# A change to a kernel

A Trainium2 kernel in raw Bass. Each change is traced through the code before it is run; then its result is given, and at the end why.

## The inputs

From the reference program:

~~~python
D_MODEL = 2048
BATCH = 1
SEQ = 256
DEPTH = 2
N_MIXERS = 2
RMS_EPS = 1e-6
LN_EPS = 1e-5
CONV_WIDTH = 31
DA_HEADS = 8
DA_HEAD_DIM = D_MODEL // (2 * DA_HEADS)
DA_V_DIM = 2 * DA_HEAD_DIM
ROPE_THETA = 500000.0
ROT_DIM = DA_HEAD_DIM // 4
Q_BLOCK = 128
D_FF = 5504
FFN_CONV_WIDTH = 3
N_CONF = (DEPTH + 1) // 2
N_ATTN = DEPTH // 2
kernel_name = "hybrid_conformer_diffattn_convffn"
_drawn_inputs = setup_inputs
def setup_inputs(seed: int = 0) -> dict:
    key = jax.random.key(seed)
    ks = jax.random.split(key, 32)
    f32 = jnp.float32
    D, F = D_MODEL, D_FF
    def nrm(k, shape, scale):
        return jax.random.normal(k, shape, f32) * scale
    x = jax.random.normal(ks[0], (BATCH, SEQ, D), f32)
    positions = jnp.broadcast_to(jnp.arange(SEQ, dtype=jnp.int32)[None, :], (BATCH, SEQ))
    return {
        "x": x,
        "positions": positions,
        "norm_mix": 1.0 + nrm(ks[1], (DEPTH, D), 0.01),
        "norm_ffn": 1.0 + nrm(ks[2], (DEPTH, D), 0.01),
        "norm_final": 1.0 + nrm(ks[3], (D,), 0.01),
        "conv_w_in": nrm(ks[4], (N_CONF, D, 2 * D), D ** -0.5),
        "conv_b_in": nrm(ks[5], (N_CONF, 2 * D), 0.01),
        "conv_dw": nrm(ks[6], (N_CONF, CONV_WIDTH, D), CONV_WIDTH ** -0.5),
        "conv_dw_b": nrm(ks[7], (N_CONF, D), 0.01),
        "conv_ln_g": 1.0 + nrm(ks[8], (N_CONF, D), 0.01),
        "conv_ln_b": nrm(ks[9], (N_CONF, D), 0.01),
        "conv_w_out": nrm(ks[10], (N_CONF, D, D), D ** -0.5),
        "conv_b_out": nrm(ks[11], (N_CONF, D), 0.01),
        "attn_w_qkv": nrm(ks[12], (N_ATTN, D, 2 * DA_HEADS * DA_HEAD_DIM * 2 + DA_HEADS * DA_V_DIM), D ** -0.5),
        "attn_lq1": nrm(ks[13], (N_ATTN, DA_HEAD_DIM), 0.1),
        "attn_lk1": nrm(ks[14], (N_ATTN, DA_HEAD_DIM), 0.1),
        "attn_lq2": nrm(ks[15], (N_ATTN, DA_HEAD_DIM), 0.1),
        "attn_lk2": nrm(ks[16], (N_ATTN, DA_HEAD_DIM), 0.1),
        "attn_subln_g": 1.0 + nrm(ks[17], (N_ATTN, DA_V_DIM), 0.01),
        "attn_w_o": nrm(ks[18], (N_ATTN, DA_HEADS * DA_V_DIM, D), (DA_HEADS * DA_V_DIM) ** -0.5),
        "ffn_w_gate": nrm(ks[19], (DEPTH, D, F), D ** -0.5),
        "ffn_w_up": nrm(ks[20], (DEPTH, D, F), D ** -0.5),
        "ffn_dw": nrm(ks[21], (DEPTH, FFN_CONV_WIDTH, F), FFN_CONV_WIDTH ** -0.5),
        "ffn_dw_b": nrm(ks[22], (DEPTH, F), 0.01),
        "ffn_w_down": nrm(ks[23], (DEPTH, F, D), F ** -0.5),
    }
def setup_inputs(seed=0):
    import zlib
    import numpy as np
    out = dict(_drawn_inputs(seed))
    spreads = {}
    factors = {'norm_mix': 5.653,
     'norm_ffn': 6.009,
     'norm_final': 34.613,
     'conv_b_in': 5.719,
     'conv_ln_g': 5.95,
     'conv_ln_b': 5.543,
     'conv_b_out': 9.286,
     'attn_lq1': 64.0,
     'attn_lk1': 51.52,
     'attn_subln_g': 64.0,
     'ffn_dw_b': 8.0,
     'conv_dw_b': 6.0,
     'attn_lq2': 5.556,
     'attn_lk2': 6.058}
    for name, (base, spread) in spreads.items():
        noise = np.random.default_rng([zlib.crc32(name.encode()), seed]).standard_normal(out[name].shape)
        drawn = base * np.exp(spread * noise) if base else spread * noise
        out[name] = __import__('jax').numpy.asarray(drawn.astype(out[name].dtype))
    for name, factor in factors.items():
        out[name] = (out[name] * factor).astype(out[name].dtype)
    return out
~~~

## The kernel

This version passes the check below. Parts that the changes do not touch are left out, as marked.

~~~python
from contextlib import ExitStack
import numpy as np
import concourse.bass as bass
from concourse import mybir
P = 128
F32 = mybir.dt.float32
F32R = mybir.dt.float32r
I32 = mybir.dt.int32
ALU = mybir.AluOpType
ACT = mybir.ActivationFunctionType
AX = mybir.AxisListType
HEADS = 8
# ... lines 13 to 19 left out
BLOCK_TILES = 16
# ... lines 21 to 32 left out
class Steps:
    def __init__(self, engine, sem):
        self.engine, self.sem, self.base, self.i, self.per, self.k = engine, sem, 0, 0, 0, 0
    def turn(self, i, per):
        self.i, self.per, self.k = i, per, 0
    def done(self, turns=1):
# ... lines 39 to 41 left out
    def mark(self, instruction):
        instruction.then_inc(self.sem, 1)
# ... lines 44 to 47 left out
    def wait(self, k=None):
        self.engine.wait_ge(self.sem, self.value(self.k if k is None else k))
def trunk(nc, x_in, positions, norm_mix, norm_ffn, norm_final, conv_w_in, conv_b_in, conv_dw, conv_dw_b,
          conv_ln_g, conv_ln_b, conv_w_out, conv_b_out, attn_w_qkv, attn_lq1, attn_lk1, attn_lq2, attn_lk2,
          attn_subln_g, attn_w_o, ffn_w_gate, ffn_w_up, ffn_dw, ffn_dw_b, ffn_w_down, rope_rows, out):
    _, T, D = x_in.shape
    F = ffn_w_gate.shape[2]
    TAPS = conv_dw.shape[1]
    FTAPS = ffn_dw.shape[1]
    KD, KF, TB = D // P, F // P, T // P
    PAD, FPAD = TAPS - 1, FTAPS - 1
    SCALE = float(P) ** -0.5
    ROT = 32
    assert T == 256 and TB == 2 and KD == 16 and D == HEADS * 2 * P and F % P == 0 and KF % 2 == 1
    DOWN = [min(BLOCK_TILES, KF - k) for k in range(0, KF, BLOCK_TILES)]
    ND = len(DOWN)
    assert ND == 3
    B, C = {}, {}
    blocks = chunks = 0
    for name, nb, ncks in [("conv_in", 2 * KD, 2 * KD), ("conv_out", KD, KD), ("up0", 2 * KF, 2 * KF),
                           ("down0", ND * KD, KD), ("qk", 2 * KD, 2 * KD), ("v", KD, KD), ("wo", KD, KD),
                           ("up1", 2 * KF, 2 * KF), ("down1", ND * KD, KD)]:
        B[name], C[name] = blocks, chunks
        blocks, chunks = blocks + nb, chunks + ncks
    PE_TAPS = TAPS // 2
    AHEAD = TAPS - 4
# ... lines 74 to 76 left out
    for name, count in [("up0", 2 * KF), ("qk", 2 * KD), ("v", KD), ("up1", 2 * KF)]:
        CORR[name], n = n, n + count
    GATE = {"up0": 0, "up1": KF}
    ACTED = {"up0": KD, "up1": KD + KF}
    BATCH = 4
    OPER, n = {}, 0
    for name, count in [("norm", KD // BATCH), ("conv_out", KD), ("up0", KF), ("down0", KD), ("attn", KD),
                        ("wo", KD), ("up1", KF)]:
        OPER[name], n = n, n + count
    OPER["end"] = n
    SQ = {name: n * KD for n, name in enumerate(["input", "conv_out", "down0", "wo", "down1"])}
    SQA = {name: 2 + n * (KD + 1) for n, name in enumerate(SQ)}
    STAT = {name: n for n, name in enumerate(SQ)}
    with ExitStack() as ctx:
        def sb(name, shape, dt=F32, stack=ctx):
            return stack.enter_context(nc.sbuf_tensor("sb_" + name, shape, dt))
        def sem(name):
            return ctx.enter_context(nc.semaphore(name))
        stage = sb("stage", [P, STAGES, BLOCK_TILES * P])
# ... lines 96 to 102 stand in the diff
        rms_t = sb("rms_t", [P, T])
        sq_sum = sb("sq_sum", [P, T])
        square = sb("square", [P, 2, T])
        corr = sb("corr", [P, BANKS, T])
# ... lines 107 to 110 left out
        par_d = sb("par_d", [P, 7 * KD])
        par_c = sb("par_c", [P, 4 * KD + 2])
        par_f = sb("par_f", [P, 2, 4 * KF])
        subln = sb("subln", [P, 2])
        rope_c = sb("rope_c", [ROT, 2])
        cos_t = sb("cos_t", [ROT, T])
# ... lines 117 to 127 stand in the diff
        x_rows = sb("x_rows", [P, TB, D], stack=start_mem)
        rows_d = sb("rows_d", [7 * KD, P], stack=start_mem)
        rows_c = sb("rows_c", [4 * KD + 2, P], stack=start_mem)
        rows_f = sb("rows_f", [2 * KF, FTAPS + 1, P], stack=start_mem)
        rows_t = sb("rows_t", [TAPS, D], stack=start_mem)
        pos_i = sb("pos_i", [ROT, T], I32, stack=start_mem)
        turns_2pi = sb("turns_2pi", [ROT, T], stack=start_mem)
        lam_rows = sb("lam_rows", [P, 4, P], stack=start_mem)
        lam_prod = sb("lam_prod", [P, 2, P], stack=start_mem)
        lam_sum = sb("lam_sum", [P, 2], stack=start_mem)
# ... lines 138 to 148 stand in the diff
        heads_op = sb("heads_op", [P, KD, 2 * T], F32R, stack=attn_mem)
        probs_t = sb("probs_t", [P, HEADS, 3 * P], stack=attn_mem)
        qk_t = sb("qk_t", [P, 4, T], stack=attn_mem)
        rot = sb("rot", [ROT, 2, T], stack=attn_mem)
# ... lines 153 to 163 left out
        v_feat = sb("v_feat", [P, 4, T], stack=attn_mem)
        v_tok = sb("v_tok", [P, 2, TB, 2 * P], stack=attn_mem)
        o_sq = sb("o_sq", [P, 2, 2 * T], stack=attn_mem)
        o_sum = sb("o_sum", [P, 2, T], stack=attn_mem)
# ... lines 168 to 177 stand in the diff
        landed = [sem(f"landed{s}") for s in range(STAGES)]
        x_loaded = [sem(f"x_loaded{h}") for h in range(2)]
        par_d_loaded, par_c_loaded, par_f_loaded, rope_loaded, lam_loaded, stored = map(
            sem, ["par_d_loaded", "par_c_loaded", "par_f_loaded", "rope_loaded", "lam_loaded", "stored"])
        hi_ready, lo_ready, pieces_done = map(sem, ["hi_ready", "lo_ready", "pieces_done"])
        evacuated = sem("evacuated")
        corr_ready = sem("corr_ready")
        gate_ready, gate_acted = sem("gate_ready"), sem("gate_acted")
        value_ready, operand_hi, operand_ready = map(sem, ["value_ready", "operand_hi", "operand_ready"])
        squared, sq_added = sem("squared"), sem("sq_added")
        stat_ready, root_ready, rms_ready = map(sem, ["stat_ready", "root_ready", "rms_ready"])
        consts_ready = sem("consts_ready")
        par_turned, par_kept = sem("par_turned"), sem("par_kept")
        x_turned, x_kept, x_scaled = map(sem, ["x_turned", "x_kept", "x_scaled"])
        diag_ready, last_gated, last_taps, first_conv, shift_ready, deviated, dev_squared, dev_added, ln_ready, ln_root, ln_scaled, ln_silu = map(
            sem, ["diag_ready", "last_gated", "last_taps", "first_conv", "shift_ready", "deviated", "dev_squared", "dev_added", "ln_ready", "ln_root", "ln_scaled",
                  "ln_silu"])
        qk_ready, scored, biased, exped, prob_ready, prob_turned, prob_kept = map(
            sem, ["qk_ready", "scored", "biased", "exped", "prob_ready", "prob_turned", "prob_kept"])
        v_ready, v_turned, v_kept, o_ready, o_squared, o_summed, o_stat, o_root, o_normed = map(
            sem, ["v_ready", "v_turned", "v_kept", "o_ready", "o_squared", "o_summed", "o_stat", "o_root",
# ... lines 199 to 205 stand in the diff
        w_in_v, w_out_v, w_qkv_v, w_o_v = map(tiled, (conv_w_in[0], conv_w_out[0], attn_w_qkv[0], attn_w_o[0]))
        gate_v, up_v, down_v = ([tiled(w[l]) for l in range(2)] for w in (ffn_w_gate, ffn_w_up, ffn_w_down))
        block = ctx.enter_context(nc.Block())
        @block.sync
        def _(sp):
            def load(i, n, view, k0, tiles, chunk, before="split"):
                per, first = n
                if before == "split":
                    sp.wait_ge(lo_ready, 2 * per * i + 2 * (first - STAGES) + 2 - SPLIT0)
                elif before == "used":
                    sp.wait_ge(pieces_done, 2 * per * i + 2 * (first - STAGES) + 2)
                slot = first % STAGES
                sp.dma_start(stage[:, slot, 0:tiles * P].rearrange("p (k n) -> p k n", n=P),
# ... lines 219 to 230 left out
            def up(base, layer):
                with sp.Fori(0, KF // 2) as i:
                    up_turn(i, base, layer)
                up_turn(KF // 2, base, layer, 1)
            def down(base, layer):
                with sp.Fori(0, KD // 4) as i:
                    for j in range(4):
                        for q in range(ND):
                            load(i, (4 * ND, base + ND * j + q), down_v[layer], BLOCK_TILES * q, DOWN[q], 4 * i + j)
            half = D // 2
            for h in range(2):
                for b in range(TB):
                    sp.dma_start(x_rows[:, b, h * half:(h + 1) * half],
                                 x_in[0].rearrange("(b p) d -> b p d", p=P)[b][:, h * half:(h + 1) * half]
                                 ).then_inc(x_loaded[h], 16)
            conv_in_turn(0, None)
            for layer in range(2):
                sp.dma_start(rows_f[layer * KF:(layer + 1) * KF, 0:FTAPS, :],
                             ffn_dw[layer].rearrange("k (c p) -> c k p", p=P)).then_inc(par_f_loaded, 16)
                sp.dma_start(rows_f[layer * KF:(layer + 1) * KF, FTAPS, :],
                             ffn_dw_b[layer].rearrange("(c p) -> c p", p=P)).then_inc(par_f_loaded, 16)
            with sp.Fori(1, KD // 2) as i:
                conv_in_turn(i)
            plain(0, B["conv_out"], w_out_v, "used")
            with sp.Fori(1, KD // 4) as i:
                plain(i, B["conv_out"], w_out_v)
            up(B["up0"], 0)
            down(B["down0"], 0)
            with sp.Fori(0, HEADS) as i:
                for j in range(4):
                    load(i, (4, B["qk"] + j), w_qkv_v, 0, KD, 2 * i + j % 2 + j // 2 * KD)
            with sp.Fori(0, KD // 4) as i:
                for j in range(4):
                    load(i, (4, B["v"] + j), w_qkv_v, 0, KD, 4 * i + j + 2 * KD)
            with sp.Fori(0, KD // 4) as i:
                plain(i, B["wo"], w_o_v)
# ... lines 267 to 276 stand in the diff
            nc.gpsimd.memset(mask[:, :, :], 0.0).then_inc(consts_ready, 1)
            nc.gpsimd.memset(ones[:, :], 1.0).then_inc(consts_ready, 1)
            pool.wait_ge(consts_ready, 3)
            nc.gpsimd.affine_select(out=ident[:, :], in_=ident[:, :], compare_op=ALU.not_equal, fill=1.0, base=0,
# ... lines 281 to 293 left out
            own.mark(nc.gpsimd.tensor_scalar(ang[:, :], quot[:, :], rope_c[:, 0:1], None, ALU.mult))
            own.wait()
            for s in SCALES:
                own.mark(nc.gpsimd.tensor_scalar(quot[:, :], ang[:, :], float(2.0 ** -s / (2 * np.pi)), MAGIC,
                                                 ALU.mult, ALU.add))
# ... lines 299 to 301 left out
                for c in two_pi_pieces(s, PIECE_COUNT):
                    own.mark(nc.gpsimd.tensor_scalar(turns_2pi[:, :], quot[:, :], -c, None, ALU.mult))
# ... lines 304 to 309 left out
            nc.gpsimd.tensor_scalar(quot[:, :], ang[:, :], -1.0, None, ALU.mult).then_inc(angle_ready, 1)
            own.done()
        @block.scalar
        def _(act):
# ... lines 314 to 324 left out
            for n, v in enumerate((attn_lq1, attn_lq2, attn_lk1, attn_lk2)):
                act.dma_start(lam_rows[:, n, :], v[0:1, :].to_broadcast([P, P])).then_inc(lam_loaded, 16)
# ... lines 327 to 330 left out
            def hi(i, n, h, tiles=BLOCK_TILES, free=True):
# ... lines 332 to 337 left out
                nc.scalar.activation(w_hi[:, (2 * first + h) % PIECES, 0:size],
                                     stage[:, first % STAGES, off:off + size], ACT.Copy).then_inc(hi_ready, 1)
            def copy_corr(i, base_block, block_n, chunk_n, corr_n):
                act.wait_ge(pieces_done, 2 * 4 * i + 2 * (base_block + block_n) + 2)
                nc.scalar.activation(corr[:, chunk_n % BANKS, :], acc[:, chunk_n % BANKS, T:2 * T],
                                     ACT.Copy).then_inc(corr_ready, 1)
            def operand(i, dst, src, scale, oper):
                nc.scalar.activation(dst, src, ACT.Copy, scale=scale).then_inc(operand_hi, 1)
            def rms_root(n):
                act.wait_ge(stat_ready, n + 1)
                nc.scalar.activation(rms_t[:, :], aux[:, 3, T:2 * T], ACT.Sqrt, bias=const[:, 0:1],
                                     scale=1.0 / D).then_inc(root_ready, 1)
            act.wait_ge(par_kept, 1)
            with act.Fori(0, KD // BANKS) as i:
                for j in range(BANKS):
                    c = BANKS * i + j
                    act.wait_ge(x_kept, BANKS * i + j + 1)
                    act.wait_ge(sq_added, SQA["input"] - 1 + BANKS * i + j)
                    nc.scalar.activation(square[:, j % 2, :], resid[:, c, :], ACT.Square).then_inc(squared, 1)
                    nc.scalar.activation(x_op[:, c, :], resid[:, c, :], ACT.Copy,
                                         scale=par_d[:, bass.ds(c, 1)]).then_inc(x_scaled, 1)
            act.wait_ge(lam_summed, 1)
            nc.scalar.activation(lam_exp[:, :], lam_sum[:, :], ACT.Exp).then_inc(lam_exped, 1)
            def dev_square(c, j):
                act.wait_ge(deviated, c + 1)
                act.wait_ge(dev_added, c + 1)
                nc.scalar.activation(dev_sq[:, j, :], conv[:, c, :], ACT.Square).then_inc(dev_squared, 1)
            def conv_in_turn(i, first):
                for e in range(2):
                    if not first:
                        dev_square(2 * i + e - 2, e)
                    elif e == 0:
                        rms_root(STAT["input"])
                    act.wait_ge(evacuated, 4 * i + 2 * e + 2 + BANKS)
                    nc.scalar.activation(acted[:, e, :], scaled[:, 1, :], ACT.Sigmoid,
                                         bias=par_d[:, bass.ds(6 * KD + 2 * i + e, 1)]).then_inc(gate_acted, 1)
            conv_in_turn(0, True)
            with act.Fori(1, KD // 2 - 1) as i:
                conv_in_turn(i, False)
            for k in range(PE_TAPS):
                ins = nc.scalar.activation(diagonals[:, k * P:(k + 1) * P], ident[:, :], ACT.Copy,
                                           scale=taps[:, KD - 1, TAPS - PE_TAPS + k:TAPS - PE_TAPS + k + 1])
# ... lines 380 to 382 left out
            nc.scalar.activation(cos_t[:, :], cos_t[:, :], ACT.Sin, bias=const[0:ROT, 2:3],
                                 scale=-1.0).then_inc(angle_acted, 1)
            nc.scalar.activation(sin_t[:, :], sin_t[:, :], ACT.Sin, scale=rope_c[:, 1:2]).then_inc(angle_acted, 1)
# ... lines 386 to 391 left out
            nc.scalar.activation(ln_var[:, :], ln_var[:, :], ACT.Sqrt, bias=const[:, 1:2]).then_inc(ln_root, 1)
            for b in range(KD // BATCH):
                act.wait_ge(ln_scaled, b + 1)
                for c in range(BATCH * b, BATCH * (b + 1)):
                    nc.scalar.activation(conv[:, c, :], conv[:, c, :], ACT.Silu,
                                         bias=par_c[:, 2 * KD + c:2 * KD + c + 1],
                                         scale=par_c[:, KD + c:KD + c + 1]).then_inc(ln_silu, 1)
                act.wait_ge(ln_silu, BATCH * (b + 1))
                nc.scalar.activation(conv_op[:, BATCH * b:BATCH * (b + 1), 0:T], conv[:, BATCH * b:BATCH * (b + 1), :],
                                     ACT.Copy).then_inc(operand_hi, 1)
# ... lines 402 to 409 stand in the diff
                    for j in range(4):
# ... lines 411 to 430 stand in the diff
            def up_turn(i, name, layer, first=None, pairs=2):
                for e in range(pairs):
                    n = B[name] + 2 * e
                    f = 2 * i + e
                    hi(i, (4, n + 2), 0)
                    copy_corr(i, B[name], 2 * e, C[name] + 2 * e, 0)
# ... lines 437 to 440 left out
                    else:
                        rms_root(STAT[first])
# ... lines 443 to 445 left out
                    nc.scalar.activation(acted[:, e, :], scaled[:, e, :], ACT.Silu,
                                         bias=par_f[:, layer, bass.ds(FTAPS * KF + f, 1)]).then_inc(gate_acted, 1)
                    copy_corr(i, B[name], 2 * e + 1, C[name] + 2 * e + 1, 0)
                    hi(i, (4, n + 3), 1)
            def up(name, layer, before):
                up_turn(0, name, layer, before)
                warm_up(ACT.Silu)
                with act.Fori(1, KF // 2) as i:
                    up_turn(i, name, layer)
                up_turn(KF // 2, name, layer, pairs=1)
# ... lines 456 to 462 stand in the diff
                        if e == 0 and b == 0:
                            act.wait_ge(biased, i)
                        lo, up_ = (0, P) if b == 0 else (P, 3 * P)
                        nc.scalar.activation(expo[:, e, lo:up_], score[:, e, lo:up_], ACT.Exp,
                                             bias=biases[:, 2 * e + b:2 * e + b + 1], scale=SCALE,
                                             accum_out=sums[:, 2 * e + b:2 * e + b + 1]).then_inc(exped, 1)
            def keep_probs(i):
                act.wait_ge(prob_turned, i)
                nc.scalar.activation(probs_t[:, i - 1, :], aux[:, 2, 0:3 * P], ACT.Copy).then_inc(prob_kept, 1)
            def qk_turn(i, before):
                for j in range(4):
                    hi(i, (4, B["qk"] + j + 2), 0)
                    copy_corr(i, B["qk"], j, C["qk"] + j, 0)
                    if j == 0 and not before:
                        rms_root(STAT["down0"])
# ... lines 478 to 484 left out
            with act.Fori(1, HEADS) as i:
                qk_turn(i, True)
            def root_of(i, e):
                act.wait_ge(o_stat, 2 * i + e + 1)
                nc.scalar.activation(o_rms[:, e, :], aux[:, 3, e * T:(e + 1) * T], ACT.Sqrt, bias=const[:, 0:1],
                                     scale=1.0 / (2 * P)).then_inc(o_root, 1)
            def keep_v(i, e):
                act.wait_ge(v_turned, 2 * i + e + 1)
                nc.scalar.activation(v_tok[:, e, :, :].rearrange("p b v -> p (b v)"), aux[:, 0, :],
                                     ACT.Copy).then_inc(v_kept, 1)
            def squares_of(i, e):
                act.wait_ge(o_ready, 2 * i + e + 1)
                nc.scalar.activation(o_sq[:, e, :], aux[:, 1 + e, :], ACT.Square).then_inc(o_squared, 1)
            def heads_hi(i, e):
                act.wait_ge(o_normed, 2 * i + e + 1)
                for v in range(2):
                    operand(i, heads_op[:, 4 * i + 2 * e + v, 0:T], o_n[:, e, v * T:(v + 1) * T],
                            subln[:, v:v + 1], 0)
            def v_turn(i, first):
                for j in range(4):
                    hi(i, (4, B["v"] + j + 2), 0)
                    copy_corr(i, B["v"], j, C["v"] + j, 0)
# ... lines 507 to 523 left out
            warm_up(ACT.Sqrt)
            with act.Fori(1, KD // 4) as i:
# ... lines 526 to 529 left out
            root_of(last, 0)
            squares_of(last, 1)
            heads_hi(last, 0)
            root_of(last, 1)
# ... lines 534 to 549 stand in the diff
            def lo(i, n, h, tiles=BLOCK_TILES):
                per, first = n
                size, off = pieces_of(tiles)[h] * P, h * pieces_of(tiles)[0] * P
                dve.wait_ge(hi_ready, 2 * per * i + 2 * first + h + 1 - SPLIT0)
# ... lines 554 to 561 left out
            def low_part(dst, src, scale, count):
                dve.wait_ge(operand_hi, count)
                nc.vector.scalar_tensor_tensor(out=dst[:, T:2 * T], in0=src, scalar=scale,
                                               in1=dst[:, 0:T].bitcast(F32), op0=ALU.mult,
                                               op1=ALU.subtract).then_inc(operand_ready, 1)
            def add_square(i, per, count, slot, sq):
                dve.wait_ge(squared, per * i + count)
                dve.wait_ge(sq_added, sq)
                nc.vector.tensor_tensor(sq_sum[:, :], sq_sum[:, :], square[:, slot, :],
                                        ALU.add).then_inc(sq_added, 1)
            def rms(n):
                dve.wait_ge(root_ready, n + 1)
                nc.vector.reciprocal(rms_t[:, :], rms_t[:, :]).then_inc(rms_ready, 1)
                nc.vector.memset(sq_sum[:, :], 0.0).then_inc(sq_added, 1)
                dve.wait_ge(rms_ready, n + 1)
            for e in range(2):
                nc.vector.memset(gate_in[:, e, 0:FPAD], 0.0).then_inc(evacuated, 1)
                nc.vector.memset(glu[:, e, 0:PAD], 0.0).then_inc(dev_added, 1)
            nc.vector.memset(const[:, 0:1], RMS_EPS).then_inc(evacuated, 1)
            nc.vector.memset(const[:, 1:2], LN_EPS).then_inc(evacuated, 1)
            nc.vector.memset(const[:, 2:3], float(np.pi / 2)).then_inc(sq_added, 1)
            nc.vector.memset(sq_sum[:, :], 0.0).then_inc(sq_added, 1)
# ... lines 584 to 586 left out
            keep(0, par_d[:, :], acc[:, 0, 0:7 * KD])
            with dve.Fori(0, KD // BANKS) as i:
                for j in range(BANKS):
                    dve.wait_ge(x_turned, BANKS * i + j + 1)
                    nc.vector.tensor_copy(resid[:, BANKS * i + j, :], aux[:, j, 0:T]).then_inc(x_kept, 1)
# ... lines 592 to 608 left out
            def scale_chunk(i, e):
                for g in range(2):
                    dve.wait_ge(pieces_done, 2 * 4 * i + 2 * (2 * e + g) + 2)
                    nc.vector.tensor_tensor(scaled[:, g, :], acc[:, 2 * e + g, 0:T], rms_t[:, :],
                                            ALU.mult).then_inc(evacuated, 1)
# ... lines 614 to 663 left out
            for c in range(2):
                nc.vector.tensor_tensor(conv[:, c, :], conv[:, c, :], neg_shift[:, :], ALU.add).then_inc(deviated, 1)
# ... lines 666 to 682 left out
            nc.vector.tensor_tensor(conv[:, KD - 1, :], aux[:, 1, 0:T], part[:, 0, :], ALU.add).then_inc(deviated, 1)
# ... lines 684 to 697 left out
            nc.vector.scalar_tensor_tensor(out=ln_var[:, :], in0=aux[:, 2, 0:T], scalar=1.0 / D, in1=ln_msq[:, :],
                                           op0=ALU.mult, op1=ALU.subtract).then_inc(ln_ready, 1)
# ... lines 700 to 703 left out
            def ln_scale(b):
                nc.vector.tensor_tensor(conv[:, batch(b), :], conv[:, batch(b), :],
                                        ln_msq[:, :].unsqueeze(1).to_broadcast([P, BATCH, T]),
                                        ALU.mult).then_inc(ln_scaled, 1)
# ... lines 708 to 756 left out
            def down_turn(i, name, gain, last, final_turn=False):
                for j in range(4):
                    m = 4 * i + j
                    for q in range(ND):
                        n = ND * j + q
                        more = not (final_turn and n + 2 >= 4 * ND)
                        if more:
                            lo(i, (4 * ND, B[name] + n + 2), 0, DOWN[(q + 2) % ND])
                        if q == ND - 1:
                            residual_chunk(i, 4 * ND, B[name] + n, C[name] + j, m, 0.0)
                        if more:
                            lo(i, (4 * ND, B[name] + n + 2), 1, DOWN[(q + 2) % ND])
                    next_operand(i, name, j, m, gain, last)
            def down(name, gain, last):
                turns = KD // 4
                with dve.Fori(0, turns - 1 if last else turns) as i:
                    own.turn(i, 4)
                    down_turn(i, name, gain, last)
                if last:
                    own.turn(turns - 1, 4)
                    down_turn(turns - 1, name, gain, last, True)
                own.done(turns)
            def hidden_low(i, name, e):
                low_part(hidden[:, 2 * i + e, :], acted[:, e, :], 1.0, OPER[name] + 2 * i + e + 1)
            def up_turn(i, name, layer, first=None, pairs=2):
                for e in range(pairs):
# ... lines 783 to 786 left out
                    nc.vector.tensor_tensor(summed[:, 0, :], acc[:, (C[name] + 2 * e) % BANKS, 0:T],
                                            corr[:, (C[name] + 2 * e) % BANKS, :], ALU.add).then_inc(evacuated, 1)
# ... lines 789 to 795 left out
                    dve.wait_ge(evacuated, 4 * i + C[name] + 2 * e + 1 + BANKS)
# ... lines 797 to 819 left out
                    dve.wait_ge(evacuated, 4 * i + C[name] + 2 * e + 2 + BANKS)
# ... lines 821 to 823 left out
                    nc.vector.tensor_tensor(acted[:, e, :], acted[:, e, :], summed[:, 1, :],
                                            ALU.mult).then_inc(value_ready, 1)
# ... lines 826 to 849 left out
            def maxima(i):
# ... lines 851 to 860 left out
                nc.vector.tensor_scalar(biases[:, :], maxes[:, :], -SCALE, None, ALU.mult).then_inc(biased, 1)
# ... lines 862 to 909 left out
            def o_scale(i, e):
# ... lines 911 to 913 left out
                for v in range(2):
                    ins = nc.vector.tensor_tensor(o_n[:, e, v * T:(v + 1) * T], aux[:, 1 + e, v * T:(v + 1) * T],
                                                  o_rms[:, e, :], ALU.mult)
# ... lines 917 to 922 left out
            def v_turn(i, first):
                for j in range(4):
                    lo(i, (4, B["v"] + j + 2), 0)
                    chunk_sum(summed[:, j % 2, :], i, C["v"] + j, CORR["v"] + j)
                    lo(i, (4, B["v"] + j + 2), 1)
                    nc.vector.tensor_tensor(v_feat[:, j, :], summed[:, j % 2, :], rms_t[:, :],
                                            ALU.mult).then_inc(v_ready, 1)
# ... lines 930 to 945 left out
            with dve.Fori(1, KD // 4) as i:
# ... lines 947 to 955 left out
            o_scale(last, 1)
            heads_lo(last, 1)
            own.done()
# ... lines 959 to 971 stand in the diff
                         between=None):
                bank = chunk_n % BANKS
                if first:
                    pe.wait_ge(evacuated, 4 * i + chunk_n + 1)
                k = 0
                for h, size in enumerate(pieces_of(tiles)):
                    pe.wait_ge(lo_ready, 2 * blocks_per_turn * i + 2 * block_n + h + 1 - SPLIT0)
                    slot = (2 * block_n + h) % PIECES
                    for q in range(size):
                        if between:
                            between(k)
                        for tile, count in arrivals:
                            if tile == k:
                                pe.wait_ge(operand_ready, count)
                        ins = products(bank, slot, q, operand, k0 + k, first and k == 0, last and k == tiles - 1)
                        k += 1
                    ins.then_inc(pieces_done, 1)
            def products(bank, slot, q, operand, k, begin, end):
                nc.tensor.matmul(acc[:, bank, :], w_hi[:, slot, q * P:(q + 1) * P], operand[:, k, :],
                                 start=begin, stop=end, skip_group_check=True)
                return nc.tensor.matmul(acc[:, bank, T:2 * T], w_lo[:, slot, q * P:(q + 1) * P],
                                        operand[:, k, 0:T], start=False, stop=end, skip_group_check=True)
            def stat(n, sq):
                pe.wait_ge(sq_added, sq)
                nc.tensor.matmul(aux[:, 3, T:2 * T], ones[:, :], sq_sum[:, :], start=True,
                                 stop=True).then_inc(stat_ready, 1)
            def turn_rows(bank, at, src, rows):
                return nc.tensor.transpose(aux[:, bank, at:at + rows], src, ident[0:rows, 0:rows])
            pe.wait_ge(consts_ready, CONSTS)
            pe.wait_ge(par_d_loaded, 16 * 4)
            nc.tensor.transpose(acc[:, 0, 0:7 * KD], rows_d[:, :], ident[0:7 * KD, 0:7 * KD]).then_inc(par_turned, 1)
            for c in range(KD):
                if c % (KD // 2) == 0:
                    pe.wait_ge(x_loaded[c // (KD // 2)], 16 * TB)
                if c >= BANKS:
                    pe.wait_ge(x_kept, c + 1 - BANKS)
                for b in range(TB):
                    ins = nc.tensor.transpose(aux[:, c % BANKS, b * P:(b + 1) * P],
                                              x_rows[:, b, c * P:(c + 1) * P], ident[:, :])
# ... lines 1011 to 1047 left out
            nc.tensor.matmul(aux[:, 1, 0:T], ones[:, :], conv[:, 0, :], start=True, stop=True).then_inc(shift_ready, 1)
            conv_in_turn(1, True)
            with pe.Fori(2, KD // 2) as i:
# ... lines 1051 to 1053 left out
            for k in range(PE_TAPS):
                tap = TAPS - PE_TAPS + k
                ins = nc.tensor.matmul(aux[:, 1, 0:T], diagonals[:, k * P:(k + 1) * P], glu[:, 1, tap:tap + T],
# ... lines 1057 to 1060 left out
            for n in range(2):
                pe.wait_ge(evacuated, C["conv_out"] + n + 1)
            for h in range(2):
                for n in range(2):
                    pe.wait_ge(lo_ready, 2 * (B["conv_out"] + n) + h + 1 - SPLIT0)
                for q in range(KD // 2):
# ... lines 1067 to 1069 left out
                    for n in range(2):
                        ins = products((C["conv_out"] + n) % BANKS, (2 * (B["conv_out"] + n) + h) % PIECES, q,
# ... lines 1072 to 1076 left out
            for j in range(2, 4):
                block_mm(0, 4, B["conv_out"] + j, C["conv_out"] + j, conv_op, 0, KD, True, True)
            def plain(name, operand):
                with pe.Fori(1, KD // 4) as i:
                    for j in range(4):
                        block_mm(i, 4, B[name] + j, C[name] + j, operand, 0, KD, True, True)
            def up(name, before):
                arrivals = ((0, OPER[name] - 1), (KD - 1, OPER[name]))
                block_mm(0, 4, B[name], C[name], normed, 0, KD, True, True, arrivals)
                stat(STAT[before], SQA[before] + KD)
                for j in range(1, 4):
                    block_mm(0, 4, B[name] + j, C[name] + j, normed, 0, KD, True, True)
                with pe.Fori(1, KF // 2) as i:
                    for j in range(4):
# ... lines 1091 to 1104 stand in the diff
            def scores(i):
                pe.wait_ge(qk_ready, 4 * i)
                for e in range(2):
                    nc.tensor.matmul(aux[:, e, 0:P], qk_t[:, e, 0:P], qk_t[:, 2 + e, 0:P], start=True, stop=True)
                    ins = nc.tensor.matmul(aux[:, e, P:3 * P], qk_t[:, e, P:2 * P], qk_t[:, 2 + e, :], start=True,
                                           stop=True)
                ins.then_inc(scored, 1)
            def turn_probs(i):
                pe.wait_ge(prob_ready, i)
                for b in range(3):
                    ins = nc.tensor.transpose(aux[:, 2, b * P:(b + 1) * P], probs[:, b * P:(b + 1) * P], ident[:, :])
                ins.then_inc(prob_turned, 1)
            def qk_turn(i, before):
                for j in range(4):
                    block_mm(i, 4, B["qk"] + j, C["qk"] + j, normed, 0, KD, True, True,
# ... lines 1120 to 1122 left out
                    elif j == 0:
                        stat(STAT["down0"], SQA["down0"] + KD)
# ... lines 1125 to 1127 left out
            with pe.Fori(1, HEADS) as i:
                qk_turn(i, True)
            def turn_v(i, e):
# ... lines 1131 to 1133 left out
                for b in range(TB):
                    for v in range(2):
                        ins = nc.tensor.transpose(aux[:, 0, (2 * b + v) * P:(2 * b + v + 1) * P],
                                                  v_feat[:, 2 * e + v, b * P:(b + 1) * P], ident[:, :])
                ins.then_inc(v_turned, 1)
            def outputs(i, e):
                pe.wait_ge(v_kept, 2 * i + e + 1)
                head = 2 * i + e
                for v in range(2):
                    nc.tensor.matmul(aux[:, 1 + e, v * T:(v + 1) * T], v_tok[:, e, 0, v * P:(v + 1) * P],
                                     probs_t[:, head, 0:T], start=True, stop=False, skip_group_check=True)
                    ins = nc.tensor.matmul(aux[:, 1 + e, v * T + P:(v + 1) * T], v_tok[:, e, 1, v * P:(v + 1) * P],
                                           probs_t[:, head, T:T + P], start=False, stop=True, skip_group_check=True)
                ins.then_inc(o_ready, 1)
            def o_stats(i, e):
                pe.wait_ge(o_summed, 2 * i + e + 1)
                nc.tensor.matmul(aux[:, 3, e * T:(e + 1) * T], ones[:, :], o_sum[:, e, :], start=True,
                                 stop=True).then_inc(o_stat, 1)
            def v_turn(i, first):
                for j in range(4):
                    block_mm(i, 4, B["v"] + j, C["v"] + j, normed, 0, KD, True, True)
# ... lines 1155 to 1170 left out
            with pe.Fori(1, KD // 4) as i:
# ... lines 1172 to 1183 left out
                    o_stats(last, 1)
            block_mm(0, 4, B["wo"], C["wo"], heads_op, 0, KD, True, True,
                     ((0, OPER["wo"] - 4), (KD - 4, OPER["wo"] - 2), (KD - 2, OPER["wo"])), last_heads)
            for j in range(1, 4):
# ... lines 1188 to 1203 stand in the diff
          "attn_lk2", "attn_subln_g", "attn_w_o", "ffn_w_gate", "ffn_w_up", "ffn_dw", "ffn_dw_b", "ffn_w_down"]
def kernel(**inputs):
    import concourse.bacc as bacc
    from concourse.bass_utils import run_bass_kernel_spmd
    nc = bacc.Bacc("TRN2", target_bir_lowering=False, num_devices=1, dynamic_dma_scratch_size=1024)
    arrays = {f"in_{name}": np.ascontiguousarray(inputs[name]) for name in _NAMES}
    half = 16
    frequency = np.float32(ROPE_THETA) ** (-np.arange(half, dtype=np.float32) / np.float32(half))
    arrays["in_rope_rows"] = np.stack([np.tile(frequency, 2), np.repeat([-1.0, 1.0], half)], 1).astype(np.float32)
# ... lines 1213 to 1218 left out
~~~

## The check

Each version is built for the chip and then run in the instruction-level simulator with its race detector on. The run must end, and the outputs must be finite and agree with the reference within bounds. A version can fail by a data race, a semaphore race, a deadlock, NaN or inf, wrong values, a read of memory that it has not written, or a refusal by the build. The simulator fills memory that was never written with NaN and refuses most reads of bytes that still belong to an earlier tile.

## Change 1, to the kernel above

~~~diff
--- before.py
+++ after.py
@@ -96,7 +96,19 @@
         w_hi = sb("w_hi", [P, PIECES, BLOCK_TILES // 2 * P], F32R)
         w_lo = sb("w_lo", [P, PIECES, BLOCK_TILES // 2 * P], F32R)
         resid = sb("resid", [P, KD, T])
-        normed = sb("normed", [P, KD, 2 * T], F32R)
+        normed_mem = ExitStack()
+        normed = sb("normed", [P, KD, 2 * T], F32R, stack=normed_mem)
+        normed_mem.close()
+        out_rows = sb("out_rows", [P, TB, D])
+        fin = sb("fin", [P, 2, T])
+        taps = sb("taps", [P, KD, TAPS])
+        glu = sb("glu", [P, 2, PAD + T])
+        part = sb("part", [P, 2, T])
+        dev_sq = sb("dev_sq", [P, 2, T])
+        neg_shift = sb("neg_shift", [P, T])
+        ln_mean = sb("ln_mean", [P, T])
+        ln_msq = sb("ln_msq", [P, T])
+        ln_var = sb("ln_var", [P, T])
         ident = sb("ident", [P, P])
         ones = sb("ones", [P, P])
         mask = sb("mask", [P, 3, P])
@@ -117,11 +129,9 @@
         sin_t = sb("sin_t", [ROT, T])
         lam_neg = sb("lam_neg", [P, 1])
         warm = sb("warm", [P, 1])
+        row_rms = sb("row_rms", [P, TB])
         const = sb("const", [P, 3])
         conv_mem = ExitStack()
-        taps = sb("taps", [P, KD, TAPS], stack=conv_mem)
-        glu = sb("glu", [P, 2, PAD + T], stack=conv_mem)
-        part = sb("part", [P, 2, T], stack=conv_mem)
         conv = sb("conv", [P, KD, T], stack=conv_mem)
         x_op = sb("x_op", [P, KD, T], stack=conv_mem)
         start_mem = ExitStack()
@@ -138,11 +148,6 @@
         lam_exp = sb("lam_exp", [P, 2], stack=start_mem)
         start_mem.close()
         conv_op = sb("conv_op", [P, KD, 2 * T], F32R, stack=conv_mem)
-        dev_sq = sb("dev_sq", [P, 2, T], stack=conv_mem)
-        neg_shift = sb("neg_shift", [P, T], stack=conv_mem)
-        ln_mean = sb("ln_mean", [P, T], stack=conv_mem)
-        ln_msq = sb("ln_msq", [P, T], stack=conv_mem)
-        ln_var = sb("ln_var", [P, T], stack=conv_mem)
         diagonals = sb("diagonals", [P, PE_TAPS * P], stack=conv_mem)
         conv_mem.close()
         attn_mem = ExitStack()
@@ -168,10 +173,6 @@
         o_rms = sb("o_rms", [P, 2, T], stack=attn_mem)
         o_n = sb("o_n", [P, 2, 2 * T], stack=attn_mem)
         attn_mem.close()
-        out_mem = ExitStack()
-        fin = sb("fin", [P, KD, T], stack=out_mem)
-        out_rows = sb("out_rows", [P, TB, D], stack=out_mem)
-        out_mem.close()
         hidden = sb("hidden", [P, KF, 2 * T], F32R)
         acc = ctx.enter_context(nc.psum_tensor("acc", [P, BANKS, 2 * T], F32))
         aux = ctx.enter_context(nc.psum_tensor("aux", [P, 4, 2 * T], F32))
@@ -199,7 +200,9 @@
                   "o_normed"])
         angle_ready, angle_abs, angle_acted, lam_summed, lam_exped = map(
             sem, ["angle_ready", "angle_abs", "angle_acted", "lam_summed", "lam_exped"])
-        fin_ready, fin_turned, fin_copied = map(sem, ["fin_ready", "fin_turned", "fin_copied"])
+        fin_ready, fin_turned, fin_copied, row_root, row_rms_ready = map(
+            sem, ["fin_ready", "fin_turned", "fin_copied", "row_root", "row_rms_ready"])
+        row_scaled = [sem(f"row_scaled{b}") for b in range(TB)]
         dve_step, pool_step = sem("dve_step"), sem("pool_step")
         def tiled(w):
             return w.rearrange("(k p) (c n) -> p k c n", p=P, n=P)
@@ -267,10 +270,12 @@
             up(B["up1"], 1)
             down(B["down1"], 1)
             out_v = out[0].rearrange("(b p) d -> b p d", p=P)
-            sp.wait_ge(fin_copied, KD)
-            for b in range(TB):
-                sp.dma_start(out_v[b], out_rows[:, b, :]).then_inc(stored, 16)
-            sp.wait_ge(stored, 16 * TB)
+            for h in range(2):
+                for b in range(TB):
+                    sp.wait_ge(row_scaled[b], h + 1)
+                    sp.dma_start(out_v[b][:, h * half:(h + 1) * half],
+                                 out_rows[:, b, h * half:(h + 1) * half]).then_inc(stored, 16)
+            sp.wait_ge(stored, 16 * 2 * TB)
         @block.gpsimd
         def _(pool):
             nc.gpsimd.memset(ident[:, :], 0.0).then_inc(consts_ready, 1)
@@ -402,8 +407,11 @@
             def residual_chunk(i, chunk, m, gain, sq, last, j):
                 act.wait_ge(evacuated, 4 * i + chunk + 1 + BANKS)
                 act.wait_ge(sq_added, sq + 4 * i + j - 1)
-                if not last:
-                    operand(i, normed[:, m, 0:T], resid[:, m, :], par_d[:, bass.ds(gain * KD + m, 1)], 0)
+                scale = par_d[:, bass.ds(gain * KD + m, 1)]
+                if last:
+                    nc.scalar.activation(fin[:, j % 2, :], resid[:, m, :], ACT.Copy, scale=scale).then_inc(fin_ready, 1)
+                else:
+                    operand(i, normed[:, m, 0:T], resid[:, m, :], scale, 0)
                 nc.scalar.activation(square[:, j % 2, :], resid[:, m, :], ACT.Square).then_inc(squared, 1)
             def out_projection(name, gain, ahead=True):
                 with act.Fori(0, KD // 4) as i:
@@ -411,20 +419,31 @@
                         hi(i, (4, B[name] + j + 2), 0)
                         hi(i, (4, B[name] + j + 2), 1)
                         residual_chunk(i, C[name] + j, 4 * i + j, gain, SQA[name], False, j)
-            def down_turn(i, name, gain, last, final_turn=False):
+            def keep_rows(i, j):
+                act.wait_ge(fin_turned, 4 * i + j + 1)
+                nc.scalar.activation(out_rows[:, :, bass.ds((4 * i + j) * P, P)],
+                                     aux[:, j % 2, 0:T].rearrange("p (b q) -> p b q", b=TB),
+                                     ACT.Copy).then_inc(fin_copied, 1)
+            def down_turn(i, name, gain, last, first_turn=False, final_turn=False):
                 for j in range(4):
                     for q in range(ND):
                         n = ND * j + q
                         if not (final_turn and n + 2 >= 4 * ND):
                             for h in range(2):
                                 hi(i, (4 * ND, B[name] + n + 2), h, DOWN[(q + 2) % ND])
+                        if last and q == 1 and not (first_turn and j == 0):
+                            keep_rows(i - (j == 0), (j - 1) % 4)
                     residual_chunk(i, C[name] + j, 4 * i + j, gain, SQA[name], last, j)
-            def down(name, gain, last):
+            def down(name, gain):
+                with act.Fori(0, KD // 4) as i:
+                    down_turn(i, name, gain, False)
+            def last_down(name, gain):
                 turns = KD // 4
-                with act.Fori(0, turns - 1 if last else turns) as i:
-                    down_turn(i, name, gain, last)
-                if last:
-                    down_turn(turns - 1, name, gain, last, True)
+                down_turn(0, name, gain, True, first_turn=True)
+                with act.Fori(1, turns - 1) as i:
+                    down_turn(i, name, gain, True)
+                down_turn(turns - 1, name, gain, True, final_turn=True)
+                keep_rows(turns - 1, 3)
             def hidden_high(i, name, e):
                 act.wait_ge(value_ready, GATE[name] + 2 * i + e + 1)
                 operand(i, hidden[:, 2 * i + e, 0:T], acted[:, e, :], 1.0, 0)
@@ -456,7 +475,7 @@
                 hidden_high(KF // 2, name, 0)
             out_projection("conv_out", 2)
             up("up0", 0, "conv_out")
-            down("down0", 1, False)
+            down("down0", 1)
             def exps(i):
                 for e in range(2):
                     for b in range(TB):
@@ -534,16 +553,14 @@
             heads_hi(last, 1)
             out_projection("wo", 3)
             up("up1", 1, "wo")
-            down("down1", 4, True)
-            rms_root(STAT["down1"])
-            with act.Fori(0, KD // 2) as i:
-                for j in range(2):
-                    act.wait_ge(fin_turned, 2 * i + j + 1)
-                    c = 2 * i + j
-                    for b in range(TB):
-                        ins = nc.scalar.activation(out_rows[:, b, bass.ds(c * P, P)], aux[:, j, b * P:(b + 1) * P],
-                                                   ACT.Copy)
-                    ins.then_inc(fin_copied, 1)
+            last_down("down1", 4)
+            act.wait_ge(stat_ready, STAT["down1"] + 1)
+            nc.scalar.activation(row_rms[:, :], aux[:, 3, T:T + TB], ACT.Sqrt, bias=const[:, 0:1],
+                                 scale=1.0 / D).then_inc(row_root, 1)
+            act.wait_ge(row_rms_ready, 1)
+            for h in range(2):
+                rows = out_rows[:, 1, h * D // 2:(h + 1) * D // 2]
+                nc.scalar.activation(rows, rows, ACT.Copy, scale=row_rms[:, 1:2]).then_inc(row_scaled[1], 1)
         @block.vector
         def _(dve):
             own = Steps(dve, dve_step)
@@ -959,13 +976,13 @@
             out_projection("wo", 3, lambda m: 0.0)
             up("up1", 1, "wo")
             down("down1", 4, True)
-            rms(STAT["down1"])
-            with dve.Fori(0, KD // 2) as i:
-                for j in range(2):
-                    c = 2 * i + j
-                    nc.vector.scalar_tensor_tensor(out=fin[:, c, :], in0=resid[:, c, :],
-                                                   scalar=par_d[:, bass.ds(4 * KD + c, 1)], in1=rms_t[:, :],
-                                                   op0=ALU.mult, op1=ALU.mult).then_inc(fin_ready, 1)
+            dve.wait_ge(row_root, 1)
+            nc.vector.reciprocal(row_rms[:, :], row_rms[:, :]).then_inc(row_rms_ready, 1)
+            dve.wait_ge(row_rms_ready, 1)
+            dve.wait_ge(fin_copied, KD)
+            for h in range(2):
+                rows = out_rows[:, 0, h * D // 2:(h + 1) * D // 2]
+                nc.vector.tensor_scalar(rows, rows, row_rms[:, 0:1], None, ALU.mult).then_inc(row_scaled[0], 1)
         @block.tensor
         def _(pe):
             def block_mm(i, blocks_per_turn, block_n, chunk_n, operand, k0, tiles, first, last, arrivals=(),
@@ -1091,14 +1108,26 @@
                         block_mm(i, 4, B[name] + j, C[name] + j, normed, 0, KD, True, True)
                 for j in range(2):
                     block_mm(KF // 2, 4, B[name] + j, C[name] + j, normed, 0, KD, True, True)
-            def down(name, hidden_name):
+            def turn_out(i, j):
+                pe.wait_ge(fin_ready, 4 * i + j + 1)
+                for b in range(TB):
+                    ins = nc.tensor.transpose(aux[:, j % 2, b * P:(b + 1) * P], fin[:, j % 2, b * P:(b + 1) * P],
+                                              ident[:, :])
+                ins.then_inc(fin_turned, 1)
+            def down_turn(i, name, arrivals, last=False, first_turn=False):
+                for j in range(4):
+                    for q in range(ND):
+                        block_mm(i, 4 * ND, B[name] + ND * j + q, C[name] + j, hidden, BLOCK_TILES * q, DOWN[q],
+                                 q == 0, q == ND - 1, arrivals[q] if j == 0 else ())
+                        if last and q == 0 and not (first_turn and j == 0):
+                            turn_out(i - (j == 0), (j - 1) % 4)
+            def down(name, hidden_name, last=False):
                 base = OPER[hidden_name]
                 arrivals = [((0, base + 16),), ((0, base + 32),), ((0, base + KF - 1), (DOWN[2] - 1, base + KF))]
-                with pe.Fori(0, KD // 4) as i:
-                    for j in range(4):
-                        for q in range(ND):
-                            block_mm(i, 4 * ND, B[name] + ND * j + q, C[name] + j, hidden, BLOCK_TILES * q, DOWN[q],
-                                     q == 0, q == ND - 1, arrivals[q] if j == 0 else ())
+                if last:
+                    down_turn(0, name, arrivals, last, True)
+                with pe.Fori(1 if last else 0, KD // 4) as i:
+                    down_turn(i, name, arrivals, last)
             plain("conv_out", conv_op)
             up("up0", "conv_out")
             down("down0", "up0")
@@ -1188,16 +1217,13 @@
                 block_mm(0, 4, B["wo"] + j, C["wo"] + j, heads_op, 0, KD, True, True)
             plain("wo", heads_op)
             up("up1", "wo")
-            down("down1", "up1")
-            stat(STAT["down1"], SQA["down1"] + KD)
-            for c in range(KD):
-                pe.wait_ge(fin_ready, c + 1)
-                if c >= 2:
-                    pe.wait_ge(fin_copied, c - 1)
-                for b in range(TB):
-                    ins = nc.tensor.transpose(aux[:, c % 2, b * P:(b + 1) * P], fin[:, c, b * P:(b + 1) * P],
-                                              ident[:, :])
-                ins.then_inc(fin_turned, 1)
+            down("down1", "up1", True)
+            turn_out(KD // 4 - 1, 3)
+            pe.wait_ge(sq_added, SQA["down1"] + KD)
+            for b in range(TB):
+                ins = nc.tensor.matmul(aux[:, 3, T + b:T + b + 1], sq_sum[:, b * P:(b + 1) * P], ones[:, 0:1],
+                                       start=True, stop=True)
+            ins.then_inc(stat_ready, 1)
 _OUT = (1, 256, 2048)
 _NAMES = ["x", "positions", "norm_mix", "norm_ffn", "norm_final", "conv_w_in", "conv_b_in", "conv_dw", "conv_dw_b",
           "conv_ln_g", "conv_ln_b", "conv_w_out", "conv_b_out", "attn_w_qkv", "attn_lq1", "attn_lk1", "attn_lq2",
~~~

### Trace

1. Hunks in order.
- Allocation: `normed` goes on `normed_mem`, closed at once; `out_rows`, `fin` (now [P,2,T]), `taps`, `glu`, `part`, `dev_sq`, `neg_shift`, `ln_mean`, `ln_msq`, `ln_var` follow on `ctx`, then the unchanged `ident`, `ones`, `mask`. `row_rms` is new; `conv_mem` loses eight tensors; `out_mem` goes.
- Semaphores: `row_root`, `row_rms_ready`, `row_scaled[2]` added.
- Sync: four half-row stores, each behind `row_scaled[b]`; `stored` to 64.
- Scalar: `residual_chunk` writes `fin[:, j % 2]` when last; `keep_rows` copies `aux[0/1]` to `out_rows`; `last_down`; row root and scaling of row block 1.
- Vector: `rms` and the `fin` loop go; reciprocal of `row_rms` and scaling of row block 0 come.
- Tensor: `turn_out` inside down1; two one-column matmuls into `aux[:, 3, T:T+2]`.

2. `fin` ring. ACT in down1 chunk c writes `fin[c%2]` after `keep_rows` of c-1, which waits `fin_turned >= c`. Chunk 2 therefore has `fin_turned >= 2`, so PE has finished reading chunk 0 from slot 0. Chunk 15 has `fin_turned >= 15`. Slot reuse is ordered.

3. `aux[c%2]` ring. `turn_out(c)` waits `fin_ready >= c+1`. ACT issues `keep_rows(c-1)` before the `fin(c)` activation, and the Trainium skill calls ScalarE strict FIFO, so the copy of c-2 from the same bank precedes that increment. Banks 0 and 1 alternate, so PE writing c and ACT reading c-1 are in different banks.

4. Does the interleaving deadlock? PE runs `turn_out(c-1)` after q==0 of chunk c and needs `fin(c-1)`, which ACT does after the evacuation of chunk c-1. ACT reaches `keep_rows(c-1)` in chunk c at q==1, after `hi` for blocks up to n+2. PE needs only blocks already split to pass q==0. For c=1: PE does block 3, then `turn_out(0)`; ACT has issued `hi` up to block 6 when it reaches `keep_rows(0)`. The last turn, c=15, is followed by `turn_out(3,3)` and `keep_rows(3,3)`, giving `fin_copied` 16 = KD. No cycle shows in the printed lines.

5. Final root. Matmul with `sq_sum[:, b*P:(b+1)*P]` stationary and `ones[:, 0:1]` moving gives per-token sums in column T+b. Each has `start=True`; the second clears bits in the bank, but data stays, as the Trainium skill's PSUM page states. One increment at the end covers both, since matmuls complete in order. DVE scales row block 0 after `fin_copied >= 16`. ACT scales block 1 after `row_rms_ready`, which follows its own `row_root`; that activation was issued after `keep_rows(3,3)`. Stores wait h+1 on each `row_scaled[b]`. Counts agree.

6. Which bytes does the freed `normed` share? Sizes per partition: `normed` 16·512·4 = 32768. After the close, the following tensors take that place, the same reuse that lets `conv_op` follow `start_mem`, and `attn_mem` follow `conv_mem`. With offsets from the start of `normed`: `out_rows` 0–16384, `fin` –18432, `taps` (496·4 = 1984) –20416, `glu` (572·4 = 2288) –22704, `part` –24752, `dev_sq` –26800, four 1024-byte tensors –30896. That is 1872 bytes short of 32768. Rounding `glu` up to 32 bytes adds 16 to every later offset and leaves 1856.

7. Are the ten listed tensors safe there? `taps`, `glu`, `part` and the `ln_*` group belong to the conformer convolution and its layer norm. The first write of `normed` is in `out_projection("conv_out", 2)`, behind `evacuated` of a chunk whose 16 tiles all need `conv_op`, hence the whole layer norm. `out_rows` and `fin` are written in down1, after up1's last read of `normed`. These lifetimes are disjoint.

8. What lies in the remaining 1856 bytes? `ident` at 30912–31424, `ones` at 31424–31936, and the first 832 bytes of `mask` from 31936. These are not phase-limited: Pool sets them once under `consts_ready`, and no printed line rewrites them. `normed` chunk 15 spans 30720–32768: hi half 30720–31744, low half 31744–32768.

9. Trace the write. In conv_out, i=3, j=3, m=15: `operand(i, normed[:, m, 0:T], ...)` writes 30720–31744, covering all of `ident` and the first 80 columns of `ones`. DVE's `low_part` for m=15 writes the other half, covering the last 48 columns of `ones` and the front of `mask`.

10. Is this a race? Earlier PE uses of `ident` and `ones` precede the layer norm and conv_out through semaphores. The next reader is PE: block 0 of up0 waits `operand_ready` at `OPER["up0"]` for tile 15, then `stat(STAT["conv_out"], ...)` runs. The order is fixed, so the damage is deterministic rather than racy.

11. The value read. `stat` computes `ones.T @ sq_sum` into `aux[:, 3, T:2*T]`. Column m < 80 of `ones` is now `normed[:, 15, 176+m]`, a signed scaled residual; the other columns are signed low parts. `sq_sum` is positive, so each output partition is a sum of 128 signed terms, and many of the 128 partitions come out negative. `rms_root` then applies `ACT.Sqrt` with scale 1/D and bias 1e-6 to them: the square root of a negative number, expected NaN. `rms_t` carries it through the reciprocal into `scaled` and `acted`.

12. Could it be refused as another tile's data? All these are static addresses written before being read, and the kernel's existing aliases are written through closed stacks too, so a refusal is less likely than a NaN. Later, `ident` would also spoil the attention transposes and `mask` the scores; both come after the first `stat`.

13. Weighing. The down1 pipeline and row scaling close. The certain fault on every schedule is that `ident`, `ones` and part of `mask` lie under `normed` chunk 15. It is met first at the conv_out `stat`, where negative sums under the root should give NaN; merely wrong finite values are the next possibility. The forecast is NaN on the way.

Verdict before the run: it produces NaN or inf (chance of passing: 8 in 100).

### Result

The version read memory that it had not written, or went out of bounds.

~~~text
RuntimeError: Attempt to read data for sbuf tensor sb_ones (id: 22) accessed memory that's potentially conflicting with
  - sb_normed (line 92, 
~~~

## Trying a fix

Steps 6, 8 and 9 found this fault. `sb_ones` (id 22) lies under `normed` chunk 15, and line 92 is the `return` in `sb` that allocates `sb_normed`. The message is cut there. A repair must fill the free bytes, shielding `ident`, `ones` and `mask` together.

~~~diff
--- before.py
+++ after.py
@@ -110,4 +110,5 @@
         ln_msq = sb("ln_msq", [P, T])
         ln_var = sb("ln_var", [P, T])
+        normed_rest = sb("normed_rest", [P, 468])
         ident = sb("ident", [P, P])
         ones = sb("ones", [P, P])
~~~

The ten tensors hold 7724 floats of the 8192 in `normed`; 468 more move `ident` past byte 32768, so only phase-limited tensors remain under it. The cost is 1872 bytes, which returns the total to roughly that of the passing kernel plus `row_rms`. Remaining risk: a hidden ordering fault in the down1 pipeline, chiefly the row scaling on ScalarE, which waits on `row_rms_ready` but not on `fin_copied`. Chance of passing: 80 in 100.

The patched version passed the check.

The run confirms that the overlap was the fault, and it shows no second fault behind it; the patched version was not run on a chip. The patch cures the fault by adding only space: `normed_rest` is never accessed, so no order is added and the change is kept whole. It gives up 1872 bytes per partition to an idle tensor. The ScalarE risk named in the forecast did not show. The forecast's "must" is too strong: leaving `normed` open on `ctx` would also keep `ident`, `ones` and `mask` clear of it, for about 30,900 more bytes per partition than the patch if the space allows.

## Why change 1 failed

The deciding rule is stated in the check: most reads of bytes that still belong to an earlier tile are refused. Before the change `normed` was allocated on `ctx` and kept its bytes to the end, so no later tensor could fall under it.

The printed part of the message does not name the reading instruction; the likely one is the matmul in `stat(STAT["conv_out"], ...)`. By the code a chip would be harmed: `ones` and `ident` would really hold residual values there (not run).

The trace in hindsight. The forecast named the wrong outcome, NaN, though it reached the right cause. Steps 6 to 9 decided it. Step 12 is false: "a refusal is less likely than a NaN". The simulator refused the read, by the very rule stated in the check. Step 13 has the fault met first at the conv_out `stat`, which is likely, but the NaN that it forecasts at the root comes after that matmul and was not reached. Step 11's "expected NaN" is a guess that no run tested. The failing run does not test the down1 pipeline of steps 2 to 5; the patched version keeps it and passed. The damage to `ident` and `mask` is absent there.

To carry over. When a tensor's stack is closed early so that later allocations share its bytes, sum the sizes that follow against its size, and check that no tensor that falls within it, the last partly covered one included, has to keep a value while it is in use. Under a checker that refuses most reads of bytes of an earlier tile, expect the refusal, most likely at the first such read and before any bad value spreads.
